# A change to a kernel

A Trainium2 kernel in raw Bass. Each change is traced through the code before it is run; then its result is given, and at the end why.

## The inputs

From the reference program:

~~~python
D_MODEL = 1024
BATCH = 1
SEQ = 512
DEPTH = 2
DEC_BATCH = 8
DEC_SEQ = 8
PAST_LEN = 4096
PAGE_SIZE = 128
EXPAND = 2
D_MIX = EXPAND * D_MODEL
D_SSD = D_MIX // 2
D_RET = D_MIX // 4
D_POOL = D_MIX // 4
SSD_HEAD_DIM = 64
SSD_HEADS = D_SSD // SSD_HEAD_DIM
SSD_GROUPS = 2
SSD_HPG = SSD_HEADS // SSD_GROUPS
SSD_STATE = 128
CONV_WIDTH = 4
CONV_DIM = D_SSD + 2 * SSD_GROUPS * SSD_STATE
SSD_CHUNK = 128
RET_HEADS = 8
RET_HEAD_DIM = D_RET // RET_HEADS
RET_CHUNK = 128
ROPE_BASE = 10000.0
POOL_WINDOWS = (2, 4, 8, 16)
POOL_GROUPS = len(POOL_WINDOWS)
POOL_GROUP_DIM = D_POOL // POOL_GROUPS
POOL_BUF = max(POOL_WINDOWS) - 1
EPS = 1e-6
IN_SIZES = (D_SSD, CONV_DIM, SSD_HEADS, D_RET, D_RET, D_RET, D_RET, D_POOL, D_POOL)
D_IN_PROJ = sum(IN_SIZES)
kernel_name = "hymba_style_ssd_retention_pool_decoder_step"
_drawn_inputs = setup_inputs
def setup_inputs(seed: int = 0) -> dict:
    key = jax.random.key(seed)
    ks = jax.random.split(key, 20)
    f32 = jnp.float32
    nrm = lambda k, s: jax.random.normal(k, s, f32)
    x_prompt = nrm(ks[0], (BATCH, SEQ, D_MODEL))
    x_sample = nrm(ks[1], (DEC_BATCH, DEC_SEQ, D_MODEL))
    state_ssm = 0.1 * nrm(ks[2], (DEPTH, DEC_BATCH, SSD_HEADS, SSD_HEAD_DIM, SSD_STATE))
    state_conv = nrm(ks[3], (DEPTH, DEC_BATCH, CONV_WIDTH - 1, CONV_DIM))
    state_ret = 0.1 * nrm(ks[4], (DEPTH, DEC_BATCH, RET_HEADS, RET_HEAD_DIM, RET_HEAD_DIM))
    state_pool = nrm(ks[5], (DEPTH, DEC_BATCH, POOL_BUF, D_POOL))
    norm_w = 1.0 + 0.02 * nrm(ks[6], (DEPTH, D_MODEL))
    w_in = nrm(ks[7], (DEPTH, D_MODEL, D_IN_PROJ)) * D_MODEL ** -0.5
    conv_w = nrm(ks[8], (DEPTH, CONV_WIDTH, CONV_DIM)) * CONV_WIDTH ** -0.5
    conv_b = 0.02 * nrm(ks[9], (DEPTH, CONV_DIM))
    dt0 = jnp.exp(jax.random.uniform(ks[10], (DEPTH, SSD_HEADS), f32, math.log(1e-3), math.log(1e-1)))
    dt_bias = dt0 + jnp.log(-jnp.expm1(-dt0))
    a_log = jnp.log(jax.random.uniform(ks[11], (DEPTH, SSD_HEADS), f32, 1.0, 16.0))
    d_skip = 1.0 + 0.1 * nrm(ks[12], (DEPTH, SSD_HEADS))
    ssd_norm_w = 1.0 + 0.02 * nrm(ks[13], (DEPTH, D_SSD))
    ret_norm_w = 1.0 + 0.02 * nrm(ks[14], (DEPTH, D_RET))
    pool_w = nrm(ks[15], (DEPTH, POOL_GROUPS, POOL_GROUP_DIM, POOL_GROUP_DIM)) * POOL_GROUP_DIM ** -0.5
    pool_scale = 1.0 + 0.1 * nrm(ks[16], (DEPTH, D_POOL))
    w_out = nrm(ks[17], (DEPTH, D_MIX, D_MODEL)) * D_MIX ** -0.5
    final_norm_w = 1.0 + 0.02 * nrm(ks[18], (D_MODEL,))
    return {"x_prompt": x_prompt, "x_sample": x_sample,
            "state_ssm": state_ssm, "state_conv": state_conv, "state_ret": state_ret, "state_pool": state_pool,
            "norm_w": norm_w, "w_in": w_in, "conv_w": conv_w, "conv_b": conv_b,
            "dt_bias": dt_bias, "a_log": a_log, "d_skip": d_skip,
            "ssd_norm_w": ssd_norm_w, "ret_norm_w": ret_norm_w,
            "pool_w": pool_w, "pool_scale": pool_scale, "w_out": w_out, "final_norm_w": final_norm_w}
def setup_inputs(seed=0):
    import zlib
    import numpy as np
    out = dict(_drawn_inputs(seed))
    spreads = {}
    factors = {'ssd_norm_w': 3.532, 'ret_norm_w': 22.563, 'final_norm_w': 8.461, 'pool_scale': 5.128}
    for name, (base, spread) in spreads.items():
        noise = np.random.default_rng([zlib.crc32(name.encode()), seed]).standard_normal(out[name].shape)
        drawn = base * np.exp(spread * noise) if base else spread * noise
        out[name] = __import__('jax').numpy.asarray(drawn.astype(out[name].dtype))
    for name, factor in factors.items():
        out[name] = (out[name] * factor).astype(out[name].dtype)
    return out
~~~

## The kernel

This version passes the check below. Parts that the changes do not touch are left out, as marked.

~~~python
from contextlib import ExitStack
import numpy as np
import concourse.bass as bass
from concourse import mybir
F32 = mybir.dt.float32
F32R = mybir.dt.float32r
ALU = mybir.AluOpType
ACT = mybir.ActivationFunctionType
P = 128
DEPTH = 2
D_MODEL = 1024
SEQ = 512
NB, NT = 8, 8
SMP = NB * NT
TOK = SEQ + SMP
HALF = TOK // 2
KT = D_MODEL // P
# ... lines 18 to 35 left out
U_POOL = U_CONV + CONV_CHUNKS
U_GRET = U_POOL + 4
U_GPOOL = U_GRET + RP
U_Z = U_GPOOL + 4
U_OUT = U_Z + PAIRS
LAG = 4
# ... lines 42 to 48 stand in the diff
Y_AT = {0: (0, 1, 2), 1: (3, 4, 5), 2: (6, 7)}
RAW = 2
STRIPS = 4
def seq_of(q, i):
    return 4 * (i % 2) + 2 * (i // 2) + q
RET_SEQ_OF = [n // 2 + NB // 2 * (n % 2) for n in range(NB)]
# ... lines 55 to 76 left out
def table_places():
    at, n = {}, 0
    for name, w in (("ident", P), ("blk", P), ("causal", P), ("smask", SMP), ("bmask", 2), ("bpair", NB // 2),
                    ("cos", TOK), ("sin", TOK), ("dmask", RH * CH),
                    ("inner", RP * CH), ("edec", RH), ("sedec", RH),
                    ("cdec", RP), ("scdec", RP), ("cnt", 4 * 16), ("fnw", KT)):
        at[name] = (n, w)
# ... lines 84 to 88 left out
        self.eng, self.chain, self.of, self.n, self.last = eng, chain, of, 0, None
    def go(self, ins, signal=None, n=None, layer=None):
        if signal is None:
            self.n += 1
            signal, n = self.chain, self.n
        else:
            signal, n = self.of(signal, n, layer)
        ins.then_inc(signal, 1)
        self.last = (signal, n)
    def settle(self):
        if self.last is not None:
            self.eng.wait_ge(*self.last)
            self.last = None
# ... lines 102 to 105 left out
def trunk(nc: bass.Bass, a):
    with ExitStack() as ctx:
# ... lines 108 to 119 left out
        def sem(name, per_layer=0):
            s = ctx.enter_context(nc.semaphore(name))
            each[s.num] = per_layer
            return s
        def counted(now):
            def of(signal, n, layer=None):
                return signal, n + each[signal.num] * (now() if layer is None else layer)
            return of
        hin = place("hin", [P, 2, KT, TOK], F32R)
        w_raw = place("w_raw", [P, RAW, KT, P])
# ... lines 130 to 132 left out
        mix = place("mix", [P, 2, 2, 4, TOK], F32R)
# ... lines 134 to 147 left out
        xbc_two = place("xbc", [P, CONV_CHUNKS, TOK + SMP])
        xbc = xbc_two[:, :, 0:TOK]
        qk_at = top[0]
        qk = place("qk", [P, 2 * RP, TOK])
        x = place("x", [P, KT, TOK], at=qk_at)
        vT = place("vT", [P, RP, TOK])
# ... lines 154 to 157 left out
        tmp = place("tmp", [P, 2, TOK])
        two_at = top[0]
        ssq = place("ssq", [P, TOK])
        rstd = place("rstd", [P, TOK])
# ... lines 162 to 170 left out
        stk = place("stacked", [96, TOK])
# ... lines 172 to 183 left out
        cum = stk[0:HEADS, 0:TOK]
        ret_sq = (tmp[:, 0, :], tmp[:, 1, :], xbc[:, 8, :], xbc[:, 9, :])
        rstds = (rstd[:, :], ssq[:, :])
        sq_hi = [place(f"branch_square_high_{g}", [P, TOK], F32R, at=xbc_at + 4 * (TOK + SMP) * (8 + g))[:, :]
                 for g in range(GROUPS)]
        sq_lo = [place(f"branch_square_low_{g}", [P, TOK], F32R, at=(halo_at, cvt_at)[g])[:, :] for g in range(GROUPS)]
        z_gate = [halo[:, 0, 0:TOK], halo[:, 1, 0:TOK], cvt[:, 0, 0:TOK], cvt[:, 1, 0:TOK]]
# ... lines 191 to 198 left out
        kwm = [place("k_to_end_seq_0", [P, RP * P], at=masked)[0:SMP, :],
               place("k_to_end_seq_1", [P, RP * P], at=rw + 4 * 3072)[0:SMP, :],
               stk[0:SMP, 0:RP * P], ssq[0:SMP, 0:RP * P]]
        ones_ = place("ones", [P, P])
        ones = ones_[:, :]
        acc = ctx.enter_context(nc.psum_tensor("acc", [P, 2, 2, 512], F32))
        mb = ctx.enter_context(nc.psum_tensor("misc", [P, 4, 512], F32))
# ... lines 206 to 209 left out
        def acc_of(unit):
            return acc[:, unit % 2, :, 0:HALF]
        def halves(ap):
            return ap.rearrange("p (a n) -> p a n", a=2)
        def cols(t):
            return slice(t * CH, t * CH + (CH if t < TILES - 1 else SMP))
        def rows(t):
            return CH if t < TILES - 1 else SMP
        def cols_twice(t):
            return slice(t * CH, (t + 1) * CH)
        def strip(i):
            return slice(32 * i, 32 * (i + 1))
# ... lines 222 to 229 left out
        s_x = [sem(f"x_loaded_{i}") for i in range(4)]
# ... lines 231 to 233 left out
        w0_in = sem("first_w_part_loaded")
        w0_hi = sem("first_w_part_high")
        w0_lo = sem("first_w_part_split")
        w_hid = sem("w_high", UNITS)
        w_split = sem("w_split", UNITS)
        proj = sem("projected", UNITS)
        evac = sem("acc_read", U_OUT)
# ... lines 241 to 246 stand in the diff
        p_lo = sem("raw_h_split", KT)
        h_full = sem("h_scaled", KT)
        h_hi = sem("h_high", KT)
        h_lo = sem("h_split", KT)
        dt_s1 = sem("dt_exp", 1)
# ... lines 252 to 329 left out
        p_half = sem("last_units_projected")
        x_half = sem("last_chunks_updated")
        sq_half = sem("last_chunks_squared")
        add_half = sem("last_squares_added")
        sum_half = sem("last_norm_sum")
        x_weighted = sem("final_weights_in")
# ... lines 336 to 341 stand in the diff
        def raw_h(part, j):
            return mix[:, j // 4, part, j % 4, :]
        block = ctx.enter_context(nc.Block())
        @block.sync
        def _(sp):
            l = 0
            of = counted(lambda: l)
            def load(unit):
                sp.dma_start(w_raw[:, unit % RAW, :, :], a["w"][unit]).then_inc(s_raw[unit % RAW], 16)
            def spread(t):
# ... lines 352 to 354 left out
                if t < TILES - 1:
                    src = a["cum"][0:HEADS * SEQ].rearrange("(t n) -> t n", t=4)[t:t + 1, :]
                    sp.dma_start(decay[:, t % 2, :, :].rearrange("p h n -> p (h n)"),
                                 src.to_broadcast([P, HEADS * CH])).then_inc(done, 16)
                else:
                    src = a["cum"][HEADS * SEQ:].rearrange("(o h n) -> o h n", o=1, h=HEADS)
                    sp.dma_start(decay[:, t % 2, :, 0:SMP], src.to_broadcast([P, HEADS, SMP])).then_inc(done, 16)
# ... lines 362 to 364 left out
            def beside(l, s):
# ... lines 366 to 374 left out
                if s == 8:
# ... lines 376 to 378 left out
                    sp.dma_start(a["cum"][HEADS * SEQ:].rearrange("(h n) -> h n", h=HEADS),
                                 cum[:, SEQ:TOK]).then_inc(cum_out, 16)
                if s == 9:
# ... lines 382 to 384 left out
                    for e in range(2):
                        sp.dma_start(ecs[e * HD:(e + 1) * HD, :, :], by_head[e:e + 1].to_broadcast([HD, PAIRS, SMP]))\
                          .then_inc(ecs_in, 16)
                if s == S_RST - 1:
                    sp.wait_ge(*of(r_s, TILES - 1))
                    for e in range(2):
                        r = slice(e * HD, (e + 1) * HD)
# ... lines 392 to 426 left out
                        for i in range(4):
                            sp.wait_ge(*of(x_out[i], 16, l - 1))
                    for i in range(4):
                        sp.dma_start(x[:, 2 * i:2 * i + 2, :], a["x" if l == 0 else "x_kept"][:, 2 * i:2 * i + 2, :])\
                          .then_inc(x_back[i], 16)
# ... lines 432 to 444 stand in the diff
            for l in range(DEPTH):
                if l:
                    sp.wait_ge(*of(y_lo, KT, l - 1))
                    sp.wait_ge(*of(pool_mm, 4, l - 1))
                sp.dma_start(hvec[:, :], a["hvec"][l]).then_inc(s_par, 16)
# ... lines 450 to 463 left out
                        sp.dma_start(wdt_all[:, :], a["wdt"][l + 1]).then_inc(dt_in, 16)
                    if l + 1 < DEPTH and u in (UNITS - 4, UNITS - 2):
                        keep((u - UNITS + 4) // 2)
                    if l and u in (0, 2):
                        keep(2 + u // 2)
# ... lines 469 to 475 stand in the diff
        def _(pe):
            l = 0
            of = counted(lambda: l)
            def operands(u, k, c):
                if u < EARLY:
# ... lines 481 to 484 left out
            def products(u, half, k):
                unit = whole(l, u)
                out = acc_of(unit)[:, half, :]
                hi, lo = operands(u, k, slice(half * HALF, (half + 1) * HALF))
# ... lines 489 to 492 left out
            def dt_parts(first, end):
                for half in range(2):
                    for k in range(first, end):
                        if half == 0 and l:
                            pe.wait_ge(*of(x_new, OUT_CHUNKS + k + 1, l - 1))
                        elif half == 0 and k % 2 == 0:
                            pe.wait_ge(*of(s_x[k // 2], 16))
                        r = strip(k % 4)
                        mm = pe.matmul(mb[r, half, 0:HALF], wdt[:, k, :], halves(x[:, k, :])[:, half, :],
# ... lines 502 to 504 left out
            def dt_folded():
                pe.wait_ge(*of(dt_part_ok, 1))
                for half in range(2):
                    mm = pe.matmul(mb[0:HEADS, half, 0:HALF], fold, halves(cvt[:, 0, 0:TOK])[:, half, :],
                                   start=True, stop=True)
                mm.then_inc(dt_fold, 1)
            def project_first():
                pe.wait_ge(*of(dt_w_ok, 1))
                dt_parts(0, 2)
                for step in range(KT + LAG):
# ... lines 515 to 519 left out
                    for u, k in ((1, step - LAG), (0, step)):
# ... lines 521 to 526 left out
                        elif k == (0 if u else KT // 2):
# ... lines 528 to 545 left out
            def project(u, between=None, at=KT - 1, then=None, then_at=KT):
                pe.wait_ge(*of(w_split, u + 1))
                o = u - U_OUT
                if u == 1:
                    pe.wait_ge(*of(x_new, 2 * OUT_CHUNKS, l - 1))
                elif o < 2:
                    pe.wait_ge(*of(evac, u - 1))
                else:
                    pe.wait_ge(*of(x_new, o - 1))
                for half in range(2):
                    for k in range(KT):
                        if half == 0 and u == EARLY:
                            pe.wait_ge(*of(h_lo, k + 1))
                        if half == 0 and o == 0:
                            pe.wait_ge(*of(mix_lo, k + 1))
                        if half == 0 and o == OUT_CHUNKS:
                            pe.wait_ge(*of(y_lo, k + 1))
                        mm = products(u, half, k)
                        if half * KT + k == at and between is not None:
                            between()
                        if half * KT + k == then_at and then is not None:
                            then()
# ... lines 568 to 573 stand in the diff
                pe.wait_ge(*of(sqd, KT, at))
                for half in range(2):
                    mm = pe.matmul(mb[:, 2 + half, 0:HALF], ones, halves(last)[:, half, :], start=False, stop=True)
                mm.then_inc(nsum, 1)
            def ssd_turn(t):
                n = rows(t)
# ... lines 580 to 593 left out
            def ssd_y(t):
# ... lines 595 to 605 left out
                for j in range(PAIRS):
# ... lines 607 to 610 left out
                    for e in range(2):
                        h = 2 * j + e
                        r = slice(e * HD, (e + 1) * HD)
# ... lines 614 to 647 left out
            def ret_turn(t):
# ... lines 649 to 656 left out
                for j in range(RP):
                    for e in range(2):
                        r = slice(e * HD, (e + 1) * HD)
# ... lines 660 to 666 left out
            def ret_y(t):
# ... lines 668 to 671 left out
                for j in range(RP):
                    dst = mb[:, 0, j * P:j * P + n]
                    halves_of = [(slice(e * HD, (e + 1) * HD), slice(j * P + e * HD, j * P + (e + 1) * HD))
# ... lines 675 to 683 left out
                if t < TILES - 1:
                    for j in range(RP):
                        for e in range(2):
                            r = slice(e * HD, (e + 1) * HD)
                            c = slice(j * P + e * HD, j * P + (e + 1) * HD)
                            mm = pe.matmul(mb[r, 1, j * HD:(j + 1) * HD], kw[:, c], vtok[:, c], start=True, stop=True)
                    mm.then_inc(r_S, 1)
            def ret_inter(part):
                pe.wait_ge(*of(r0_in, 16))
                for n in range(STRIPS * part, STRIPS * (part + 1)):
                    b = RET_SEQ_OF[n]
                    for j in range(RP):
                        for e in range(2):
                            r = slice(e * HD, (e + 1) * HD)
# ... lines 698 to 702 left out
            def ret_sums(q):
# ... lines 704 to 709 left out
                for j in range(RP):
                    for e in range(2):
                        r = slice(e * HD, (e + 1) * HD)
                        c = slice(j * P + e * HD, j * P + (e + 1) * HD)
# ... lines 714 to 717 left out
            def ret_norm_sum(i):
# ... lines 719 to 723 left out
                for half in range(2):
                    mm = pe.matmul(mb[:, 2 * (i % 2) + half, 0:HALF], blk, halves(ret_sq[i])[:, half, :],
                                   start=True, stop=True)
                mm.then_inc(b_sum, 1)
            def ssd_norm_sum(g):
                pe.wait_ge(*of(b_lo, g + 1))
                pe.wait_ge(*of(b_ln, RP))
                for half in range(2):
                    out = mb[:, 2 * g + half, 0:HALF]
                    pe.matmul(out, ones_r[:, :], halves(sq_hi[g])[:, half, :], start=True, stop=False)
                    mm = pe.matmul(out, ones_r[:, :], halves(sq_lo[g])[:, half, :], start=False, stop=True)
                mm.then_inc(b_sum, 1)
            def pool_mm_(g):
# ... lines 737 to 739 left out
                for half in range(2):
                    mm = pe.matmul(dst[:, half, :], pw[:, g, :], halves(vT[:, g, :])[:, half, :],
                                   start=True, stop=True)
                mm.then_inc(pool_mm, 1)
            def project_last():
# ... lines 745 to 750 left out
                def sum_of(half):
                    out = mb[:, 2 + half, 0:HALF]
                    pe.wait_ge(add_half, half + 1)
                    pe.matmul(out, ones, halves(ssq[:, :])[:, half, :], start=True, stop=False)
                    pe.wait_ge(sq_half, 2 * half + 2)
                    pe.matmul(out, ones, halves(tmp[:, (KT - 1) % 2, :])[:, half, :], start=False,
# ... lines 757 to 768 left out
            for i in range(WARM):
                pe.matmul(mb[:, i % 2, 0:P], ones, ones, start=True, stop=True)
            for l in range(DEPTH):
# ... lines 772 to 775 left out
                for u in range(1, UNITS if l + 1 < DEPTH else UNITS - 2):
                    if U_GPOOL + 2 <= u < U_GPOOL + 6:
                        pe.wait_ge(*of(pool_out, u - U_GPOOL - 1))
                    if u == S_RST:
                        project(u, lambda: ret_inter(0), 2, lambda: ret_inter(1), KT + 1)
                    elif S_RST < u <= S_RST + 2:
                        project(u, lambda: ret_sums(u - S_RST - 1))
                    elif u == S_SST:
# ... lines 784 to 786 left out
                        project(u, beside)
                    elif u == S_SST + 1:
                        project(u, lambda: ssd_inter(1))
                        ssd_inter_turn()
                    elif u == S_SST + 2:
                        project(u, lambda: ssd_sums(0, 0))
                    elif u == S_SST + 3:
                        project(u, lambda: ssd_sums(0, 1), 2)
                        ssd_sums(1, 0)
# ... lines 796 to 802 stand in the diff
                        project(u, lambda: pool_mm_(u - U_GPOOL - 1))
                    elif u > 1 or l:
                        project(u)
                    if u == 2:
                        dt_folded()
                    if U_GPOOL < u < U_GPOOL + 4 and (u - S_SSD) % 2 == 1:
# ... lines 809 to 827 left out
        def _(eng):
# ... lines 829 to 832 left out
            def high(unit):
# ... lines 834 to 836 left out
                go(act(w_hi[:, unit % 2, :, :], w_raw[:, unit % RAW, :, :], ACT.Copy), w_hid, unit + 1, 0)
# ... lines 838 to 846 left out
            def square(j, at):
                go(act(tmp[:, j % 2, :], x[:, j, :], ACT.Square), sqd, j + 1, at)
            def rs(src, n):
                go(act(halves(rstd[:, :]), src, ACT.Ln, scale=1.0 / n, bias=eps[:, 0:1]))
                settle()
                return act(rstd[:, :], rstd[:, :], ACT.Exp, scale=-0.5)
            def norm_rstd(at):
                eng.wait_ge(*of(nsum, 1, at))
                go(rs(mb[:, 2:4, 0:HALF], D_MODEL), n_rstd, 1, at)
            def read_out(u):
                src = acc_of(whole(l, u))
                if u < U_CONV:
# ... lines 859 to 862 left out
                    go(act(halves(qk[:, i, :]), src, ACT.Copy, scale=1.0 if i < RP else HD ** -0.5), evac, u + 1)
                elif u < U_GRET:
# ... lines 865 to 868 left out
                    go(act(hb[:, w:w + HALF], src[:, 0, :], ACT.Copy))
                    go(act(hb[:, w + HALF:w + SEQ], src[:, 1, 0:SEQ - HALF], ACT.Copy))
                    go(act(hb[:, w + SEQ:].rearrange("p (b n) -> p b n", b=NB)[:, :, w:],
                           src[:, 1, SEQ - HALF:].rearrange("p (b n) -> p b n", b=NB), ACT.Copy), evac, u + 1)
                elif u < U_GPOOL:
                    go(act(halves(qk[:, RP + u - U_GRET, :]), src, ACT.Silu), evac, u + 1)
                elif u < U_Z:
# ... lines 876 to 878 left out
                    go(act(halves(tmp[:, i % 2, :]), src, ACT.Silu), evac, u + 1)
                else:
# ... lines 881 to 885 left out
                    go(act(halves(z_gate[i % 4]), src, ACT.Silu), evac, u + 1)
# ... lines 887 to 917 left out
            def two_rstd(i, n):
                for q in range(2):
# ... lines 920 to 922 left out
                    go(act(halves(rstds[q]), mb[:, 2 * q:2 * q + 2, 0:HALF], ACT.Ln, scale=1.0 / n, bias=eps[:, 0:1]),
                       b_ln, i + q + 1)
                settle()
                for q in range(2):
                    go(act(rstds[q], rstds[q], ACT.Exp, scale=-0.5), b_rstd, i + q + 1)
            def ret_slot(t):
                n = rows(t)
                eng.wait_ge(*of(rT, t + 1))
# ... lines 931 to 936 stand in the diff
            for j in range(KT):
# ... lines 938 to 944 stand in the diff
                    high(1)
                if j % 2 == 0:
                    eng.wait_ge(*of(s_x[j // 2], 16))
                raw_high(j, 0)
            for j in range(KT):
                if j >= 2:
                    eng.wait_ge(*of(sq_add, j - 1))
                square(j, 0)
            for l in range(DEPTH):
                for u in range(UNITS if l + 1 < DEPTH else UNITS - 2):
# ... lines 955 to 961 left out
                    if m >= 0:
# ... lines 963 to 967 left out
                        if m >= 2:
                            eng.wait_ge(*of(sq_add, m - 1, l + 1))
# ... lines 970 to 979 left out
                    if u == 0:
                        eng.wait_ge(*of(dt_sum, 1))
                        go(act(halves(cvt[:, 0, 0:TOK]), mb[:, 0:2, 0:HALF], ACT.Copy), dt_part_ok, 1)
# ... lines 983 to 1014 left out
                    if U_CONV < u <= U_POOL:
# ... lines 1016 to 1021 left out
                        go(act(xbc_two[:, k, SEQ:].rearrange("p (a b n) -> p a b n", a=2, b=NB),
                               sampled.unsqueeze(1).to_broadcast([P, 2, NB, NT]), ACT.Silu, bias=cb),
# ... lines 1024 to 1047 left out
                    if S_NORM <= u < S_NORM + GROUPS:
                        g = u - S_NORM
                        for j in range(4 * g, 4 * g + 4):
# ... lines 1051 to 1055 left out
                            go(act(tmp[:, j % 2, :], xbc[:, j, :], ACT.Square), b_sq, RP + j + 1)
# ... lines 1057 to 1063 left out
            def square_half(m, half):
                eng.wait_ge(x_half, 2 * half + m - (KT - 2) + 1)
                go(act(halves(tmp[:, m % 2, :])[:, half, :], halves(x[:, m, :])[:, half, :], ACT.Square),
                   sq_half, 2 * half + m - (KT - 2) + 1)
                settle()
                go(act(halves(x[:, m, :])[:, half, :], halves(x[:, m, :])[:, half, :], ACT.Copy,
                       scale=T("fnw")[:, m:m + 1]), x_weighted, 2 * half + m - (KT - 2) + 1)
            def rstd_of(half):
                r = halves(rstd[:, :])[:, half, :]
                eng.wait_ge(sum_half, half + 1)
                go(act(r, mb[:, 2 + half, 0:HALF], ACT.Ln, scale=1.0 / D_MODEL, bias=eps[:, 0:1]))
                settle()
                go(act(r, r, ACT.Exp, scale=-0.5), rstd_half, half + 1)
            settle()
            eng.wait_ge(*of(sq_add, KT - 2, DEPTH))
# ... lines 1079 to 1085 left out
        def _(eng):
# ... lines 1087 to 1090 left out
            def split(unit):
                eng.wait_ge(*of(w_hid, unit + 1, 0))
                go(V.tensor_tensor(w_lo[:, unit % 2, :, :], w_raw[:, unit % RAW, :, :],
                                   w_hi[:, unit % 2, :, :].bitcast(F32), ALU.subtract), w_split, unit + 1, 0)
            def raw_low(j, at):
                eng.wait_ge(*of(p_hi, j + 1, at))
                go(V.scalar_tensor_tensor(out=raw_h(1, j), in0=x[:, j, :], scalar=v_(V_NW + j),
                                          in1=raw_h(0, j).bitcast(F32), op0=ALU.mult, op1=ALU.subtract), p_lo, j + 1, at)
# ... lines 1099 to 1105 stand in the diff
            def read_early(u):
                eng.wait_ge(*of(proj, u + 1))
                eng.wait_ge(*of(n_rstd, 1))
                settle()
                src = acc_of(whole(l, u))
                dst = vT[:, u - U_V, :] if u < U_Q else qk[:, u - U_Q, :]
                go(V.tensor_tensor(halves(dst), src, halves(rstd[:, :]), ALU.mult), evac, u + 1)
            def dt_scaled():
# ... lines 1114 to 1116 left out
                go(V.tensor_tensor(halves(dt_raw), mb[0:HEADS, 0:2, 0:HALF], halves(rstd[0:HEADS, :]), ALU.mult),
                   dt_ok, 1)
            def dt_weights(at):
                eng.wait_ge(*of(dt_in, 16, at))
                eng.wait_ge(*of(vec_in, 16, at))
                go(V.tensor_tensor(wdt[:, :, :], wdt[:, :, :], v_(V_NW, KT).unsqueeze(2).to_broadcast([P, KT, DT_W]),
                                   ALU.mult), dt_w_ok, 1, at)
            def scaled(first, end):
                eng.wait_ge(*of(dt_sum, 1))
                for j in range(first, end + 1):
                    if j < end:
                        if l and j % 2 == 0:
                            eng.wait_ge(*of(x_out[j // 2], 16, l - 1))
                        go(V.scalar_tensor_tensor(out=x[:, j, :], in0=x[:, j, :], scalar=v_(V_NW + j),
                                                  in1=rstd[:, :], op0=ALU.mult, op1=ALU.mult), h_full, j + 1)
                    if j > first:
# ... lines 1133 to 1137 left out
            def dt_part(k):
                if k == 0:
                    eng.wait_ge(*of(dt_s1, 1))
                    go(V.tensor_scalar(dt_u, dt_e, 1.0, None, ALU.add), dt_s2, 1)
# ... lines 1142 to 1144 left out
                elif k == 2:
# ... lines 1146 to 1149 left out
                    go(V.scalar_tensor_tensor(out=dt_r, in0=dt_raw, scalar=0.0, in1=dt_r, op0=ALU.max, op1=ALU.add))
                elif k == 3:
                    go(V.tensor_scalar(dt_v, dt_r, na[:, 0:1], -1.0, ALU.mult, ALU.mult))
                    go(V.tensor_copy(stk[32:32 + HEADS, 0:TOK], dt_r))
                    settle()
                    go(V.tensor_tensor_scan(cum, reset, dt_v, 0.0, ALU.mult, ALU.add))
                elif k == 4:
                    for q, (o, n, w) in enumerate(((0, TILES - 1, CH), (SEQ, NB, NT))):
                        cu = cum[:, o:o + n * w].rearrange("p (a b) -> p a b", a=n)
                        lastc = cu[:, :, w - 1:w].to_broadcast([HEADS, n, w])
# ... lines 1160 to 1165 left out
                elif k == 6:
                    eng.wait_ge(*of(wl_ok, 1))
                    go(V.tensor_tensor(stk[64:64 + HEADS, 0:TOK], dt_w, dt_r, ALU.mult))
                    settle()
                    go(V.tensor_copy(gm[0:96, 0, :].rearrange("p (a n) -> p a n", a=2), stk[:, SEQ:].unsqueeze(1).to_broadcast([96, 2, SMP])), stk_ok, 1)
            def conv(i):
# ... lines 1172 to 1179 left out
                go(V.tensor_scalar(o, h[:, 3:3 + CVO], w[3], None, ALU.mult))
                for c in (2, 1, 0):
                    settle()
                    ins = V.scalar_tensor_tensor(out=o, in0=h[:, c:c + CVO], scalar=w[c], in1=o, op0=ALU.mult,
                                                 op1=ALU.add)
# ... lines 1185 to 1188 left out
            def rotate(i):
# ... lines 1190 to 1192 left out
                go(V.stream_shuffle(cvt[:, 0, 0:TOK], q, [(p + 16) % 32 for p in range(32)]))
                settle()
                go(V.tensor_tensor(cvt[:, 1, 0:TOK], cvt[:, 0, 0:TOK], T("sin"), ALU.mult))
                go(V.tensor_tensor(q, q, T("cos"), ALU.mult))
                settle()
                go(V.tensor_tensor(q, q, cvt[:, 1, 0:TOK], ALU.add), rot, i + 1)
# ... lines 1199 to 1216 left out
            def ssd_1(t):
# ... lines 1218 to 1220 left out
                dt_b = tokv[:, t, 32:48].unsqueeze(2).to_broadcast([P, HEADS, HD])
                dw_b = tokv[:, t, 64:80].unsqueeze(2).to_broadcast([P, HEADS, HD])
                settle()
                go(V.tensor_tensor(heads(xdt[:, :]), src, dt_b, ALU.mult))
                go(V.tensor_tensor(heads(xdw[:, :]), src, dw_b, ALU.mult))
                mask = (T("causal") if t < TILES - 1 else T("smask")[0:SMP, :])
                go(V.tensor_tensor(gm[0:n, :, 0:n], mb[0:n, 2, 0:256].rearrange("p (g n) -> p g n", g=2)[:, :, 0:n],
                                   mask.unsqueeze(1).to_broadcast([n, GROUPS, n]), ALU.mult), s_xdt, t + 1)
            def ssd_weights(t):
# ... lines 1230 to 1232 left out
                for g in range(GROUPS):
                    m = decay[0:n, t % 2, 8 * g:8 * g + 8, 0:n]
                    ins = V.tensor_tensor(m, m, gm[0:n, g, 0:n].unsqueeze(1).to_broadcast([n, 8, n]), ALU.mult)
# ... lines 1236 to 1239 left out
            def c_decay(t):
                eng.wait_ge(*of(s_row, t))
                settle()
                for g in range(GROUPS):
                    ins = V.tensor_tensor(cdec_t[:, 8 * g:8 * g + 8, :], cdec_t[:, 8 * g:8 * g + 8, :],
                                          xbc[:, 10 + g, cols(t)].unsqueeze(1).to_broadcast([P, 8, CH]), ALU.mult)
# ... lines 1246 to 1249 left out
            def ssd_2(t):
                n = rows(t)
                if t < TILES - 1:
# ... lines 1253 to 1258 left out
                    else:
                        eng.wait_ge(*of(s_Y, t + 1))
                        settle()
                        go(V.tensor_tensor(heads(hT[:, :]), heads(hT[:, :]),
                                           el[:, :].unsqueeze(2).to_broadcast([P, HEADS, HD]), ALU.mult))
                        settle()
                        go(V.tensor_tensor(hT[:, :], hT[:, :], st, ALU.add), s_h, t + 1)
                    settle()
                eng.wait_ge(*of(s_Y, t + 1))
                for j in range(PAIRS):
# ... lines 1269 to 1273 left out
                    ins = V.scalar_tensor_tensor(out=y, in0=y, scalar=v_(V_DS + j), in1=src, op0=ALU.mult,
                                                 op1=ALU.add)
# ... lines 1276 to 1279 left out
            def ssd_b_seq():
                eng.wait_ge(*of(s_bt, TILES))
                settle()
                for q in range(2):
                    go(V.tensor_scalar(bseq_[:, q, :], btok[:, :, :].rearrange("p g n -> p (g n)"),
                                       T("bmask")[:, q:q + 1], None, ALU.mult), b_seq, q + 1)
            def ssd_decayed(first, end):
                eng.wait_ge(*of(hs_I, first // STRIPS + 1))
                eng.wait_ge(*of(s_row, TILES - 1))
                settle()
                for n in range(first, end):
                    b = SEQ_OF[n]
                    go(V.tensor_tensor(heads(h0[n][:, :]), heads(h0[n][:, :]),
                                       els[:, :, b:b + 1].to_broadcast([P, HEADS, HD]), ALU.mult))
            def ssd_add(q, g):
                eng.wait_ge(*of(hs_S, 2 * q + g + 1))
                settle()
                c = slice(g * 512, (g + 1) * 512)
                for i in range(STRIPS):
                    h = h0[STRIPS * q + i]
                    ins = V.tensor_tensor(h[:, c], h[:, c], mb[:, i, :], ALU.add)
# ... lines 1301 to 1304 left out
            def ssd_sample_y():
# ... lines 1306 to 1308 left out
                for i in range(2):
                    at = slice(i * HD, (i + 1) * HD)
# ... lines 1311 to 1313 left out
                    go(V.tensor_tensor(e_i, e_i, turned, ALU.mult))
                settle()
                go(V.tensor_tensor(xbc[:, 0:8, SEQ:], xbc[:, 0:8, SEQ:], ecs[:, :, :], ALU.add), hs_y, 1)
            def ret_1(t):
# ... lines 1318 to 1325 left out
                go(V.tensor_tensor(pm, mb[0:n, 0:2, :].rearrange("p e (j n) -> p e j n", n=P)[:, :, :, 0:n],
                                   dm[0:n, :, :, 0:n], ALU.mult))
                if t == TILES - 1:
                    settle()
                    go(V.tensor_tensor(pm, pm, T("smask")[0:SMP, :].unsqueeze(1).unsqueeze(1).to_broadcast([n, 2, RP, n]),
                                       ALU.mult))
                go(V.tensor_tensor(heads(kw[0:n, :], RH), heads(mb[0:n, 2, :], RH),
                                   ed.unsqueeze(2).to_broadcast([n, RH, HD]), ALU.mult))
                settle()
                if t < TILES - 1:
                    go(V.tensor_tensor(qd[:, :, :], qk[:, 0:RP, cols(t)], T("inner").rearrange("p (j n) -> p j n", j=RP),
                                       ALU.mult), r_P, t + 1)
                else:
                    for j in range(RP):
                        ins = V.tensor_tensor(qd[:, j, 0:SMP].rearrange("p (b k) -> p b k", b=NB),
                                              qk[:, j, SEQ:].rearrange("p (b k) -> p b k", b=NB),
                                              T("inner")[:, j * CH:j * CH + NT].unsqueeze(1).to_broadcast([P, NB, NT]),
                                              ALU.mult)
# ... lines 1344 to 1347 left out
            def diag(ap, e):
                r = slice(e * HD, (e + 1) * HD)
                return ap[r, :, e * HD:(e + 1) * HD]
            def ret_2(t):
# ... lines 1352 to 1356 left out
                if t < TILES - 1:
# ... lines 1358 to 1363 left out
                    else:
                        for e in range(2):
                            r = slice(e * HD, (e + 1) * HD)
                            go(V.tensor_tensor(diag(rS, e), diag(rS, e),
                                               T("cdec")[r, :].unsqueeze(2).to_broadcast([HD, RP, HD]), ALU.mult))
                        settle()
                        go(V.tensor_tensor(diag(rS, 0), diag(rS, 0), sm[0], ALU.add))
                        go(V.tensor_tensor(diag(rS, 1), diag(rS, 1), sm[1], ALU.add), r_s, t + 1)
            def ret_k_seq():
                settle()
                for m in range(NB // 2):
                    go(V.tensor_scalar(kwm[m], kw[0:SMP, :], T("bpair")[0:SMP, m:m + 1], None, ALU.mult), r_kwm, m + 1)
            def ret_sample_y():
                eng.wait_ge(*of(rs_I, 1))
                settle()
                for e in range(2):
                    r = slice(e * HD, (e + 1) * HD)
                    ins = V.tensor_tensor(qk[r, 0:RP, SEQ:], qk[r, 0:RP, SEQ:],
                                          mb[r, 3 - e, 0:RP * SMP].rearrange("p (j n) -> p j n", j=RP), ALU.add)
# ... lines 1383 to 1386 left out
            def ret_decayed():
                for q in range(2):
                    st = rs0[:, q, :, :, :]
                    go(V.tensor_tensor(st, st, T("scdec").unsqueeze(1).unsqueeze(3).to_broadcast([P, STRIPS, RP, HD]),
                                       ALU.mult))
            def ret_add(q):
# ... lines 1393 to 1395 left out
                go(V.tensor_tensor(st, st, mb[:, :, 0:RP * HD], ALU.add), rs_n, q + 1)
            def pool(i):
# ... lines 1398 to 1401 left out
                while w < WINDOWS[i]:
                    dst = bufs[0]
                    settle()
                    go(V.tensor_tensor(dst[:, 2 * w - 1:PHALO], cur[:, 2 * w - 1:PHALO], cur[:, w - 1:PHALO - w],
                                       ALU.add))
                    cur, w, bufs = dst, 2 * w, bufs[::-1]
                settle()
                go(V.tensor_tensor(cur[:, PB:PB + 16], cur[:, PB:PB + 16], T("cnt")[:, i * 16:(i + 1) * 16], ALU.mult))
                settle()
                raw = halo[:, i % 2, :]
                go(V.scalar_tensor_tensor(out=vT[:, i, 0:SEQ], in0=cur[:, PB:PB + SEQ], scalar=1.0 / WINDOWS[i],
                                          in1=raw[:, PB:PB + SEQ], op0=ALU.mult, op1=ALU.subtract))
# ... lines 1414 to 1416 left out
                go(V.scalar_tensor_tensor(out=vT[:, i, SEQ:].rearrange("p (b k) -> p b k", b=NB), in0=seqs(cur),
                                          scalar=1.0 / WINDOWS[i], in1=seqs(raw), op0=ALU.mult, op1=ALU.subtract),
# ... lines 1419 to 1421 left out
            def pool_gate(i):
                eng.wait_ge(*of(pool_mm, i + 1))
                settle()
                go(V.scalar_tensor_tensor(out=halves(vT[:, i, :]), in0=acc_of(whole(l, U_GPOOL + i)), scalar=v_(V_PS + i),
                                          in1=halves(tmp[:, i % 2, :]), op0=ALU.mult, op1=ALU.mult),
                   pool_out, i + 1)
            def ret_out(i):
# ... lines 1429 to 1431 left out
                go(V.scalar_tensor_tensor(out=q, in0=q, scalar=v_(V_RN + i), in1=rstds[i % 2], op0=ALU.mult,
                                          op1=ALU.mult), b_used, i + 1)
                settle()
                go(V.tensor_tensor(q, q, qk[:, RP + i, :], ALU.mult), ret_full, i + 1)
# ... lines 1436 to 1438 left out
            def z_use(i):
                eng.wait_ge(*of(evac, U_Z + i + 1))
                settle()
                go(V.tensor_tensor(xbc[:, i, :], xbc[:, i, :], z_gate[i % 4], ALU.mult), g_z_used, i + 1)
            go(V.memset(pad[:, :], 0.0))
            go(V.memset(stk[:, :], 0.0))
            go(V.memset(ones, 1.0))
            V.memset(eps[:, :], EPS).then_inc(eps_ok, 1)
            settle()
            dt_weights(0)
            for j in range(KT):
                if j == 1:
# ... lines 1451 to 1457 stand in the diff
                if j == 4:
                    split(1)
                raw_low(j, 0)
            for j in range(KT - 1):
                add_square(j, 0)
            for l in range(DEPTH):
                for u in range(UNITS if l + 1 < DEPTH else UNITS - 2):
# ... lines 1465 to 1472 left out
                    if o >= 0:
                        m = o % OUT_CHUNKS
                        eng.wait_ge(*of(proj, u + 1))
                        if o < OUT_CHUNKS and o % 2 == 0:
                            eng.wait_ge(*of(x_back[o // 2], 16))
                        settle()
                        go(V.tensor_tensor(halves(x[:, m, :]), halves(x[:, m, :]), acc_of(whole(l, u)), ALU.add),
                           x_new, o + 1)
# ... lines 1481 to 1487 stand in the diff
                    if u == UNITS - 4 and l + 1 < DEPTH:
                        dt_weights(l + 1)
                    if u < EARLY:
                        read_early(u)
                        if u < KT // 2:
# ... lines 1493 to 1547 left out
                    if S_NORM <= u < S_NORM + GROUPS:
                        g = u - S_NORM
                        for j in range(4 * g, 4 * g + 4):
                            eng.wait_ge(*of(b_sq, RP + j + 1))
                            settle()
                            if j % 4 == 0:
                                go(V.tensor_copy(z_gate[g], tmp[:, j % 2, :]), b_add, j + 1)
                            else:
                                go(V.tensor_tensor(z_gate[g], z_gate[g], tmp[:, j % 2, :], ALU.add), b_add, j + 1)
                        if g == 0:
                            go(V.tensor_copy(ones_r[:, :], ones))
# ... lines 1559 to 1561 left out
                    for j in Y_AT.get(u - S_NORM - GROUPS - 1, ()):
                        y = xbc[:, j, :]
                        eng.wait_ge(*of(b_rstd, RP + j // 4 + 1))
                        go(V.scalar_tensor_tensor(out=y, in0=y, scalar=v_(V_SN + j), in1=rstds[j // 4],
                                                  op0=ALU.mult, op1=ALU.mult), y_full, j + 1)
# ... lines 1567 to 1570 left out
            def x_of(m, half):
                n = 2 * half + m - (KT - 2) + 1
                xh = halves(x[:, m, :])[:, half, :]
                eng.wait_ge(p_half, n)
                settle()
                go(V.tensor_tensor(xh, xh, acc_of(whole(DEPTH - 1, UNITS - KT + m))[:, half, :], ALU.add), x_half, n)
            def square_of(half):
                s_h = halves(ssq[:, :])[:, half, :]
                eng.wait_ge(sq_half, 2 * half + 1)
                settle()
                go(V.tensor_tensor(s_h, s_h, halves(tmp[:, KT % 2, :])[:, half, :], ALU.add), add_half, half + 1)
            def out_of(first, end, half):
                eng.wait_ge(rstd_half, half + 1)
                eng.wait_ge(x_weighted, 2 * half + 2)
                settle()
                r = halves(rstd[:, :])[:, half, :].unsqueeze(1).to_broadcast([P, 2, HALF])
                for i in range(first, end):
                    two = x[:, 2 * i:2 * i + 2, half * HALF:(half + 1) * HALF]
                    go(V.tensor_tensor(two, two, r, ALU.mult), f_ok, 4 * half + i + 1)
            x_of(KT - 2, 0)
            square_of(0)
            x_of(KT - 1, 0)
            x_of(KT - 2, 1)
            square_of(1)
# ... lines 1595 to 1601 stand in the diff
            l = 0
            lane = Lane(eng, chain_p, counted(lambda: l))
            go, settle, of = lane.go, lane.settle, lane.of
            G = nc.gpsimd
            def fill(i):
                conv_ = i < CONV_CHUNKS
# ... lines 1608 to 1611 left out
                go(G.memset(hb[:, 0:w], 0.0))
                settle()
                go(G.tensor_copy(hb[:, w + SEQ:].rearrange("p (b n) -> p b n", b=NB)[:, :, 0:w], st),
                   halo_in, i + 1)
            def save(i):
# ... lines 1617 to 1623 left out
                go(G.tensor_copy(to[:, 0, :], hb[:, SEQ:w + SEQ]))
                go(G.tensor_copy(to[:, 1:, :], hb[:, w + SEQ:].rearrange("p (b n) -> p b n", b=NB)[:, :, NT:]),
                   halo_saved, i + 1)
                eng.wait_ge(*of(halo_used, i + 1))
            for l in range(DEPTH):
                eng.wait_ge(*of(proj, EARLY))
                go(G.memset(rS[:, :, :], 0.0), r_zero, 1)
# ... lines 1631 to 1640 left out
                go(G.memset(cpad[:, :, :, :], 0.0))
                settle()
                for g in range(GROUPS):
                    for q in range(2):
                        ins = G.tensor_copy(cpad[:, g, q::2, NT * q:NT * (q + 1)],
                                            xbc[:, 10 + g, SEQ:].rearrange("p (b k) -> p b k", b=NB)[:, q::2, :])
                        if g == 0 or q == 0:
                            go(ins)
                        else:
                            settle()
                            go(ins, c_ok, 1)
                eng.dma_start(a["conv_o"][l], cso[:, :, :, :]).then_inc(states_out, 16)
# ... lines 1653 to 1658 stand in the diff
                     for r in range(HD)])
def tables():
    f = np.float32
    t = np.zeros((P, TAB_N), f)
    def put(name, v):
# ... lines 1664 to 1678 left out
    half = HD // 2
# ... lines 1680 to 1699 left out
def resets():
    col = np.arange(TOK)
    start = np.where(col < SEQ, col % CH == 0, (col - SEQ) % NT == 0)
    return np.tile(np.where(start, 0.0, 1.0)[None, :], (HEADS, 1)).astype(np.float32)
_OUTS = {
    "y": (P, KT, TOK), "ssm_p": (DEPTH, P, HEADS * HD), "ssm_s": (DEPTH, NB, P, HEADS * HD),
# ... lines 1706 to 1708 left out
def lay_out(v):
# ... lines 1710 to 1739 left out
    return {
        "x": x.T.reshape(KT, P, TOK).transpose(1, 0, 2), "tab": tab, "reset": resets(), "w": w, "wdt": wdt, "vec": vec,
# ... lines 1742 to 1747 left out
def taken(r):
    y = r["y"].transpose(1, 0, 2).reshape(D_MODEL, TOK).T
# ... lines 1750 to 1763 left out
def program(bacc, arrays):
# ... lines 1765 to 1768 left out
    a["cum"] = nc.dram_tensor("cum_rows", (HEADS * TOK,), F32, kind="Internal").ap()
    a["x_kept"] = nc.dram_tensor("x_kept", (P, KT, TOK), F32, kind="Internal").ap()
# ... lines 1771 to 1779 left out
~~~

## The check

Each version is built for the chip and then run in the instruction-level simulator with its race detector on. The run must end, and the outputs must be finite and agree with the reference within bounds. A version can fail by a data race, a semaphore race, a deadlock, NaN or inf, wrong values, a read of memory that it has not written, or a refusal by the build. The simulator fills memory that was never written with NaN and refuses most reads of bytes that still belong to an earlier tile. The race detector takes semaphore waits and drains, with what follows from them, as order. Queue order serves between TensorE's matmuls and transposes, except in the row-tile case below; on another engine it does not order a compute instruction's write after an earlier compute instruction's read, whatever the distance. It also counts as data races, when nothing orders them, two engines on one PSUM bank and 32-partition quadrant, reads included; two matmuls from different row tiles of one tiling mode into one bank and quadrant; and two Pool instructions in which different Q7 cores both read or both write the same 16 partitions, the cores being counted from each operand's start partition. A wait on an engine's compute instruction covers its earlier compute instructions. Most reads of SBUF or PSUM bytes last written under another tensor's name are refused, padding included.

## Change 1, to the kernel above

~~~diff
--- before.py
+++ after.py
@@ -42,7 +42,7 @@
 EARLY = 5
 DT_AT = 3
 DT_W = 32
-WARM = 16
+WARM = 11
 OUT_CHUNKS = D_MODEL // P
 UNITS = U_OUT + 2 * OUT_CHUNKS
 CONV_ORDER = (8, 9, 10, 11, 0, 1, 2, 3, 4, 5, 6, 7)
@@ -241,6 +241,7 @@
         x_new = sem("x_updated", 2 * OUT_CHUNKS)
         sqd = sem("squared", KT)
         sq_add = sem("squares_added", KT - 1)
+        sq_all = sem("last_square_added")
         nsum = sem("norm_sum", 1)
         n_rstd = sem("norm_rstd", 1)
         p_hi = sem("raw_h_high", KT)
@@ -336,6 +337,7 @@
         rstd_half = sem("last_norm_rstd")
         f_out = sem("y_stored")
         f_ok = sem("y_ready")
+        f_ok_last = sem("y_last_pair_ready")
         chain_v, chain_a, chain_p = sem("vector_order"), sem("scalar_order"), sem("pool_order")
         def whole(l, u):
             return l * UNITS + u
@@ -432,13 +434,12 @@
             def keep(i):
                 sp.wait_ge(*of(x_new, OUT_CHUNKS + 2 * i + 2, 0))
                 sp.dma_start(a["x_kept"][:, 2 * i:2 * i + 2, :], x[:, 2 * i:2 * i + 2, :]).then_inc(x_out[i], 16)
+            first, rest = slice(0, KT // 2), slice(KT // 2, KT)
             sp.dma_start(vec[:, :], a["vec"][0]).then_inc(vec_in, 16)
+            sp.dma_start(w_raw[:, 0, first, :], a["w"][0][:, first, :]).then_inc(w0_in, 16)
             sp.dma_start(wdt_all[:, :], a["wdt"][0]).then_inc(dt_in, 16)
-            first, rest = slice(0, KT // 2), slice(KT // 2, KT)
-            for i in range(4):
+            for i in range(1, 4):
                 sp.dma_start(x[:, 2 * i:2 * i + 2, :], a["x"][:, 2 * i:2 * i + 2, :]).then_inc(s_x[i], 16)
-                if i == 0:
-                    sp.dma_start(w_raw[:, 0, first, :], a["w"][0][:, first, :]).then_inc(w0_in, 16)
                 if i == 1:
                     sp.dma_start(w_raw[:, 0, rest, :], a["w"][0][:, rest, :]).then_inc(s_raw[0], 16)
                     load(1)
@@ -469,7 +470,10 @@
             for half in range(2):
                 c = slice(half * HALF, (half + 1) * HALF)
                 for i in range(4):
-                    sp.wait_ge(f_ok, 4 * half + i + 1)
+                    if half == 1 and i == 3:
+                        sp.wait_ge(f_ok_last, 1)
+                    else:
+                        sp.wait_ge(f_ok, 4 * half + i + 1)
                     sp.dma_start(a["y"][:, 2 * i:2 * i + 2, c], x[:, 2 * i:2 * i + 2, c]).then_inc(f_out, 16)
             sp.wait_ge(f_out, 16 * 8)
         @block.tensor
@@ -568,6 +572,13 @@
                 mm.then_inc(proj, 1)
             def norm_sum(at):
                 last = tmp[:, (KT - 1) % 2, :]
+                if at:
+                    pe.wait_ge(sq_all, at)
+                    for half in range(2):
+                        mm = pe.matmul(mb[:, 2 + half, 0:HALF], ones, halves(ssq[:, :])[:, half, :],
+                                       start=True, stop=True)
+                    mm.then_inc(nsum, 1)
+                    return
                 pe.wait_ge(*of(sq_add, KT - 1, at))
                 for half in range(2):
                     pe.matmul(mb[:, 2 + half, 0:HALF], ones, halves(ssq[:, :])[:, half, :], start=True, stop=False)
@@ -796,7 +807,7 @@
                     elif u == S_SST + 4:
                         project(u, lambda: ssd_sums(1, 1), KT)
                     elif u == S_NORM + 3:
-                        project(u, lambda: (ssd_norm_sum(0), ssd_norm_sum(1)), 2)
+                        project(u, lambda: (ssd_norm_sum(0), ssd_norm_sum(1)), 4)
                     elif u == S_RN + 2:
                         project(u, lambda: (ret_norm_sum(2), ret_norm_sum(3)), KT + KT // 2)
                     elif U_GPOOL < u < U_GPOOL + 4 and (u - S_SSD) % 2 == 0:
@@ -931,6 +942,7 @@
                 if t > 0:
                     eng.wait_ge(*of(r_S, t))
                 go(act(vtok[0:n, :], mb[0:n, 3, :], ACT.Copy), r_v, t + 1)
+            eng.dma_start(x[:, 0:2, :], a["x"][:, 0:2, :]).then_inc(s_x[0], 16)
             eng.preload_act_table_set("natural_log_exp_and_others")
             eng.wait_ge(*of(eps_ok, 1))
             eng.wait_ge(*of(vec_in, 16))
@@ -938,7 +950,7 @@
                 if j == 1:
                     eng.wait_ge(w0_in, 16)
                     go(act(w_hi[:, 0, 0:KT // 2, :], w_raw[:, 0, 0:KT // 2, :], ACT.Copy), w0_hi, 1)
-                if j == 2:
+                if j == 4:
                     eng.wait_ge(*of(s_raw[0], 16))
                     go(act(w_hi[:, 0, KT // 2:KT, :], w_raw[:, 0, KT // 2:KT, :], ACT.Copy), w_hid, 1, 0)
                 if j == 4:
@@ -1099,7 +1111,9 @@
             def add_square(j, at):
                 eng.wait_ge(*of(sqd, j + 1, at))
                 settle()
-                if j == 0:
+                if j == KT - 1:
+                    go(V.tensor_tensor(ssq[:, :], ssq[:, :], tmp[:, j % 2, :], ALU.add), sq_all, at, 0)
+                elif j == 0:
                     go(V.tensor_copy(ssq[:, :], tmp[:, j % 2, :]), sq_add, j + 1, at)
                 else:
                     go(V.tensor_tensor(ssq[:, :], ssq[:, :], tmp[:, j % 2, :], ALU.add), sq_add, j + 1, at)
@@ -1451,7 +1465,7 @@
                     eng.wait_ge(w0_hi, 1)
                     go(V.tensor_tensor(w_lo[:, 0, 0:KT // 2, :], w_raw[:, 0, 0:KT // 2, :],
                                        w_hi[:, 0, 0:KT // 2, :].bitcast(F32), ALU.subtract), w0_lo, 1)
-                if j == 2:
+                if j == 4:
                     eng.wait_ge(*of(w_hid, 1, 0))
                     go(V.tensor_tensor(w_lo[:, 0, KT // 2:KT, :], w_raw[:, 0, KT // 2:KT, :],
                                        w_hi[:, 0, KT // 2:KT, :].bitcast(F32), ALU.subtract), w_split, 1, 0)
@@ -1481,7 +1495,7 @@
                         if o >= OUT_CHUNKS:
                             if l + 1 < DEPTH:
                                 raw_low(m, l + 1)
-                            if m < KT - 1:
+                            if m < KT - 1 or l + 1 < DEPTH:
                                 add_square(m, l + 1)
                             if not ahead and whole(l, u) + 2 < DEPTH * UNITS:
                                 split(whole(l, u) + 2)
@@ -1595,7 +1609,7 @@
             out_of(0, 2, 0)
             x_of(KT - 1, 1)
             out_of(2, 4, 0)
-            out_of(0, 4, 1)
+            out_of(0, 3, 1)
             lane.close()
         @block.gpsimd
         def _(eng):
@@ -1653,6 +1667,12 @@
                 eng.dma_start(a["pool_o"][l], pso[:, :, :, :]).then_inc(states_out, 16)
                 eng.wait_ge(*of(states_out, 32))
                 eng.wait_ge(*of(halo_used, 16))
+            two = x[:, KT - 2:KT, HALF:TOK]
+            r = halves(rstd[:, :])[:, 1, :].unsqueeze(1).to_broadcast([P, 2, HALF])
+            eng.wait_ge(x_weighted, 4)
+            eng.wait_ge(rstd_half, 2)
+            settle()
+            go(G.tensor_tensor(two, two, r, ALU.mult), f_ok_last, 1)
             lane.close()
 def rot_order():
     return np.array([16 * (r // 32) + r % 32 if r % 32 < 16 else 32 + 16 * (r // 32) + r % 32 - 16
~~~

### Trace

1. Hunks in order.
 - `WARM` 16 to 11: warm-up matmuls into `mb` banks 0 and 1.
 - New semaphore `sq_all`, per-layer step 0.
 - New semaphore `f_ok_last`, per-layer step 0.
 - SP prologue: `vec`, `w_raw` slot 0 first half, `wdt_all`, then x pairs 1 to 3; pair 0 leaves SP.
 - SP store: the eighth store waits for `f_ok_last`.
 - `norm_sum`: for `at` nonzero, one matmul per half over `ssq`, into `mb` banks 2 and 3.
 - `S_NORM + 3`: `between` moves from product 2 to product 4.
 - ScalarE issues the DMA of x pair 0 on `s_x[0]`.
 - ScalarE and VectorE: second half of unit 0's weight split moves from j = 2 to j = 4.
 - `add_square` gets a `KT - 1` case on `sq_all`, called for m = 7 where `l + 1 < DEPTH`.
 - VectorE's last `out_of(0, 4, 1)` becomes `(0, 3, 1)`; Pool multiplies x chunks 6 and 7, columns 288 to 575.

2. `WARM`. `pe.matmul(mb[:, i % 2, 0:P], ones, ones, start=True, stop=True)` with i = 0..10 still writes both banks. Do later reads depend on the removed five? `dt_parts` writes its own strips, `mb[r, half, 0:HALF]` with four values of r, and the reader copies `mb[:, 0:2, 0:HALF]` after `dt_sum`. All warm products give the same value in the same columns, so the count leaves no trace.

3. SP prologue and the ScalarE load. Does every `s_x` still reach 16? Pairs 1, 2, 3 come from `for i in range(1, 4)`; pair 0 from `eng.dma_start(x[:, 0:2, :], a["x"][:, 0:2, :]).then_inc(s_x[0], 16)`. Each semaphore has one DMA. The `if i == 1` branch survives, so `s_raw[0]` and `load(1)` are still issued. `w0_in` also has one DMA, the moved one. `first, rest` are bound before first use.

4. Who may touch x chunks 0 and 1 before that DMA lands? ScalarE waits `of(s_x[j // 2], 16)` at j = 0; VectorE's `raw_low(0)` waits `p_hi`; PE waits `s_x[k // 2]` for even k. ScalarE does not wait on its own DMA before the wait that names it, and the DMA is its first printed instruction after the helpers. The Trainium skill, DMA page, gives full order only at the complete increment of 16; every reader uses 16. Plain copies from ACT are HWDGE, legal without cast. Later writers of these bytes follow readers that waited.

5. Weight split at j = 4. ScalarE order: raw highs 0 to 3 (with the first half of `w_hi` at j = 1), then `w_hid` 1, then `high(1)` giving `w_hid` 2, then raw highs 4 to 7. VectorE: raw lows 0 to 3 (with `w0_lo` at j = 1), then the wait `w_hid` 1 giving `w_split` 1, then `split(1)` on `w_hid` 2 giving 2, then raw lows 4 to 7. Is there a cycle? VectorE needs at j = 4 only ScalarE work placed before `raw_high(4)`, and `raw_low(3)` needs `p_hi` 4, earlier still. The two `if j == 4` blocks stand in ascending order, so `w_hid` and `w_split` values rise in order. The SP feeds for both slots are in the prologue. PE needs `w_split` only downstream; nothing printed in the two prologues waits for PE. Closed.

6. `sq_all`. `go(..., sq_all, at, 0)` with `signal` given calls `of(sq_all, at, 0)`, giving at + 0. Calls: the prologue loop is `range(KT - 1)`, so j = 0..6. In layer 0, u = UNITS - 1 gives m = 7 and `at` = 1: count 1, and increment one makes 1. In layer 1, the loop ends at UNITS - 3, m = 5, so the branch never runs again. PE's `pe.wait_ge(sq_all, at)` with `at` = 1 matches. `sq_add` still gets 7 per layer; the final ScalarE wait is 2*7 + 6 = 20, and layer 1's six additions give 14 + 6 = 20.

7. Can VectorE hang at add_square(7)? It waits `sqd` for j = 7. ScalarE's square(7) was needed already by the old `norm_sum` (the wait on `sqd`, KT, kept below for `at` = 0). It follows `x_new` 16, which VectorE raised earlier in the same iteration, and waits `sq_add` m - 1 = 6, long met. After add_square VectorE does the split of unit UNITS + 1. Lines between on ScalarE are left out, but m = 6 has the same shape: VectorE waits for square(6) before its split. Nothing printed places square(7) behind that split.

8. `tmp[:, 1, :]` and `ssq` after the change. The old last reader of `tmp` was PE; now it is VectorE before `sq_all`. ScalarE waits `nsum` in `norm_rstd`, raised after PE's `sq_all` wait, so later `tmp` writes follow VectorE's read. PE reads `ssq` after `sq_all`; VectorE's `read_early` waits `n_rstd`, after `nsum`. In-place `ssq` additions have `settle()` before them.

9. PSUM for the new `norm_sum`: each half starts and stops its own bank, 2 and 3, so no stale partial is added. Earlier readers of those banks in layer 0 (ScalarE's `b_ln`, VectorE's earlier adds) precede square(7) or add_square(7) on their engines, and a wait covers earlier instructions. The sum equals the old seven plus the eighth. `nsum` still gains one per layer.

10. `S_NORM + 3` with `at` = 4. `half * KT + k == 4` occurs once, in half 0. Could a wait in `project` at k = 3 or 4 depend on `ssd_norm_sum`? Per-k waits exist for u = EARLY, o = 0 and o = 8. With o = 8 the k = 0 wait on `y_lo` would already have blocked the old position, since y needs `b_rstd` and so `b_sum`. For o = 0 the waits are on `mix_lo`; S_NORM's value is left out, but group 1's squares need z gates 4 to 7, the last at U_OUT - 1, and that makes S_NORM + 1 at least U_OUT - 1 and this unit at least o = 1. `acc` groups and `mb` banks are separate, so the interleaving stays clean.

11. The Pool multiply. `two` is x chunks 6 and 7, columns 288 to 575, SBUF F32; `r` is SBUF `rstd` half 1, broadcast with step 0. No PSUM, start partition 0 everywhere, so each Q7 core keeps its own 16 partitions. Order: `x_weighted` is counted 2*half + m - 6 + 1, so (6, 1) gives 3 and (7, 1) gives 4; the wait for 4 covers both weighted copies, and ScalarE's square waited for `x_half`, so VectorE's `x_of` writes are covered. `rstd_half` 2 covers the Exp on half 1, the same condition `out_of` uses. Pool's `settle()` covers its own earlier work.

12. Overlap and counts. VectorE's `out_of(0, 3, 1)` writes chunks 0 to 5 and raises `f_ok` 5, 6, 7; SP asks for 5, 6, 7 and then `f_ok_last` 1. Both engines only read `rstd`. The eighth store reads the Pool bytes after that wait, and `f_out` still totals 128. The Pool lines stand after the layer loop, so they run once. VectorE does not wait for Pool's result, so no cycle forms. `lane.close` is left out.

13. Weighing. The riskiest new access is Pool's in-place write of x chunks 6 and 7, closed by `eng.wait_ge(x_weighted, 4)` with `eng.wait_ge(rstd_half, 2)`, and by `sp.wait_ge(f_ok_last, 1)` for the store. The next is the `ssq` handoff, closed by `pe.wait_ge(sq_all, at)`. The remaining doubt lies in unprinted ScalarE lines around square(7). The forecast is a pass.

Verdict before the run: it passes the check (chance of passing: 88 in 100).

### Result

The version passed the check. It also gave the right result on a Trainium2 chip.

## Why change 1 passed

A near version deadlocked:

~~~text
DeadlockException: Deadlock detected!
simulate(): machine quiescent with 44 timeline(s) still parked — deadlock:
  core 0 I-10442: parked on SemWait { wait: SyncWait { sync_type: semaphore, id: 119, ant_name: Some("w_high"), wait_mode: sem_ge_imm, wait_value: Some(63), wait_reg: None }, receive_overhead_ns: 7 }
  core 0 I-11576: parked on SemWait { wait: SyncWait { sync_type: semaphore, id: 121, ant_name: Some("projected"), wait_mode: sem_ge_imm, wait_value: Some(65), wait_reg: None }, receive_overhead_ns: 35 }
[cut]
~~~

From that version to this one:

~~~diff
--- before.py
+++ after.py
@@ -241,5 +241,6 @@
         x_new = sem("x_updated", 2 * OUT_CHUNKS)
         sqd = sem("squared", KT)
-        sq_add = sem("squares_added", KT)
+        sq_add = sem("squares_added", KT - 1)
+        sq_all = sem("last_square_added")
         nsum = sem("norm_sum", 1)
         n_rstd = sem("norm_rstd", 1)
@@ -573,5 +574,5 @@
                 last = tmp[:, (KT - 1) % 2, :]
                 if at:
-                    pe.wait_ge(*of(sq_add, KT, at))
+                    pe.wait_ge(sq_all, at)
                     for half in range(2):
                         mm = pe.matmul(mb[:, 2 + half, 0:HALF], ones, halves(ssq[:, :])[:, half, :],
@@ -1111,5 +1112,7 @@
                 eng.wait_ge(*of(sqd, j + 1, at))
                 settle()
-                if j == 0:
+                if j == KT - 1:
+                    go(V.tensor_tensor(ssq[:, :], ssq[:, :], tmp[:, j % 2, :], ALU.add), sq_all, at, 0)
+                elif j == 0:
                     go(V.tensor_copy(ssq[:, :], tmp[:, j % 2, :]), sq_add, j + 1, at)
                 else:
~~~

The most fragile point is a count that must agree with its per-layer step. `counted` turns a wait into `n + each[signal.num] * layer`, while `go` always adds 1; that rule comes from the code.

The prologue runs `for j in range(KT - 1)`, seven additions. In the near version `sq_add` had step `KT` and layer 0's units added eight more: 7 + 8 = 15. PE waited `of(sq_add, KT, at)` with `at` = 1, which is 8 + 8 = 16. That value cannot come, so `nsum`, `n_rstd` and the next layer's projections stop.

The message fits. With UNITS recounted as 60 from the input sizes, `projected` 65 is 5 + 60, Pool's `eng.wait_ge(*of(proj, EARLY))` in layer 1. `w_high` 63 is unit 62's split, likely VectorE waiting for ScalarE, itself likely held at `norm_rstd`. The message is cut, and PE's own line is not visible in it.

This version keeps `sem("squares_added", KT - 1)`, so every complete pass adds the seven that the step assumes. The eighth addition goes to `sq_all` through `go(..., sq_all, at, 0)`. It rises once, to 1, and `pe.wait_ge(sq_all, at)` asks for 1.

The trace in hindsight. The forecast was right. Step 6 decided it: it counted one `sq_all` increment against a wait of 1, and `sq_add` as 7, 7 and 6 against the final wait of 2*7 + 6 = 20. The pass settles the simulator-side doubts: square(7) around the left-out ScalarE lines (step 7), the placement of `ssd_norm_sum` at product 4 (step 10) and the unprinted `lane.close` (step 12). Steps 7 and 10 rested partly on left-out lines, step 10 by inferring S_NORM's position. The right result on the chip was reported separately.

To carry over. When one more increment is added to a semaphore whose waits use a per-layer step, count the increments of every pass, the shorter prologue included, and compare each total with the step. An increment that only some of the passes before the last make needs its own semaphore, or a step and wait values that match the totals.
